# Rescheduled operand preparation for the two blocked feed-forward down projections (`Halves` and `blocks`)

A Trainium2 kernel in Tile, reviewed for correctness before it was run.

## The reference

~~~python
import math
import jax, jax.numpy as jnp
from jax import lax
import numpy as np
D_MODEL = 1024
BATCH = 1
SEQ = 512
DEPTH = 1
CHUNK = 64
N_HEADS = 16
N_KV_HEADS = 4
HEAD_DIM = 64
WINDOW = 128
WINDOW_CHUNKS = WINDOW // CHUNK
N_BUCKETS = 32
MAX_DISTANCE = 128
LRU_WIDTH = D_MODEL
LRU_BLOCKS = 16
LRU_BLOCK = LRU_WIDTH // LRU_BLOCKS
CONV_WIDTH = 4
LRU_C = 8.0
D_FF = 2816
RMS_EPS = 1e-6
Q_W = N_HEADS * HEAD_DIM
KV_W = N_KV_HEADS * HEAD_DIM
IN_W = Q_W + 2 * KV_W + 2 * LRU_WIDTH
N_BRANCHES = 2
NEG_INF = -1e30
kernel_name = "hybrid_rglru_swa_sink_macaron"
def rms_norm(x, g):
    xf = x.astype(jnp.float32)
    y = xf * lax.rsqrt(jnp.mean(xf * xf, axis=-1, keepdims=True) + RMS_EPS)
    return (y * g.astype(jnp.float32)).astype(x.dtype)
def swiglu(x, w1, w3, w2):
    return (jax.nn.silu(x @ w1) * (x @ w3)) @ w2
def t5_bucket(rel):
    nb = N_BUCKETS // 2
    max_exact = nb // 2
    ret = jnp.where(rel > 0, nb, 0)
    n = jnp.abs(rel)
    nf = jnp.maximum(n, 1).astype(jnp.float32)
    large = max_exact + (jnp.log(nf / max_exact) / math.log(MAX_DISTANCE / max_exact)
                         * (nb - max_exact)).astype(jnp.int32)
    large = jnp.minimum(large, nb - 1)
    return ret + jnp.where(n < max_exact, n, large)
def band_rel_bias(table):
    kb = (WINDOW_CHUNKS + 1) * CHUNK
    i = jnp.arange(CHUNK)[:, None]
    j = jnp.arange(kb)[None, :]
    buckets = t5_bucket(j - WINDOW_CHUNKS * CHUNK - i)
    return jnp.transpose(table[buckets], (2, 0, 1))
def causal_conv(x, w, b):
    s = x.shape[1]
    xp = jnp.pad(x, ((0, 0), (CONV_WIDTH - 1, 0), (0, 0)))
    y = b
    for tap in range(CONV_WIDTH):
        y = y + xp[:, tap:tap + s] * w[tap]
    return y
def rg_lru(x, wa, ba, wx, bx, lam):
    b, s, _ = x.shape
    xf = x.astype(jnp.float32)
    xb = xf.reshape(b, s, LRU_BLOCKS, LRU_BLOCK)
    r = jax.nn.sigmoid(jnp.einsum('bshi,hij->bshj', xb, wa.astype(jnp.float32)).reshape(b, s, LRU_WIDTH) + ba)
    ig = jax.nn.sigmoid(jnp.einsum('bshi,hij->bshj', xb, wx.astype(jnp.float32)).reshape(b, s, LRU_WIDTH) + bx)
    log_a = -LRU_C * r * jax.nn.softplus(-lam.astype(jnp.float32))
    a = jnp.exp(log_a)
    u = jnp.sqrt(-jnp.expm1(2.0 * log_a)) * (ig * xf)
    def combine(c1, c2):
        a1, b1 = c1
        a2, b2 = c2
        return a1 * a2, a2 * b1 + b2
    _, h = lax.associative_scan(combine, (a, u), axis=1)
    return h.astype(x.dtype)
def swa_sink_attention(q, k, v, sinks, bias):
    b, s, _ = q.shape
    nc = s // CHUNK
    kb = (WINDOW_CHUNKS + 1) * CHUNK
    rep = N_HEADS // N_KV_HEADS
    qc = q.reshape(b, nc, CHUNK, N_KV_HEADS, rep, HEAD_DIM)
    pad = ((0, 0), (WINDOW_CHUNKS * CHUNK, 0), (0, 0))
    kp = jnp.pad(k, pad).reshape(b, nc + WINDOW_CHUNKS, CHUNK, N_KV_HEADS, HEAD_DIM)
    vp = jnp.pad(v, pad).reshape(b, nc + WINDOW_CHUNKS, CHUNK, N_KV_HEADS, HEAD_DIM)
    kband = jnp.concatenate([kp[:, w:w + nc] for w in range(WINDOW_CHUNKS + 1)], axis=2)
    vband = jnp.concatenate([vp[:, w:w + nc] for w in range(WINDOW_CHUNKS + 1)], axis=2)
    sc = jnp.einsum('bnqgrd,bnkgd->bngrqk', qc, kband).astype(jnp.float32) * (HEAD_DIM ** -0.5)
    sc = sc + bias.astype(jnp.float32).reshape(N_KV_HEADS, rep, CHUNK, kb)
    key_chunk = jnp.arange(nc)[:, None] - WINDOW_CHUNKS + jnp.arange(kb)[None, :] // CHUNK
    valid = key_chunk >= 0
    sc = jnp.where(valid[None, :, None, None, None, :], sc, NEG_INF)
    sink = jnp.broadcast_to(sinks.astype(jnp.float32).reshape(1, 1, N_KV_HEADS, rep, 1, 1),
                            sc.shape[:-1] + (1,))
    p = jax.nn.softmax(jnp.concatenate([sc, sink], axis=-1), axis=-1)[..., :-1]
    o = jnp.einsum('bngrqk,bnkgd->bnqgrd', p.astype(vband.dtype), vband)
    return o.reshape(b, s, Q_W)
def setup_inputs(seed: int = 0) -> dict:
    key = jax.random.key(seed)
    ks = jax.random.split(key, 32)
    f32 = jnp.float32
    L, D = DEPTH, D_MODEL
    def nrm(k, shape, scale):
        return jax.random.normal(k, shape, f32) * scale
    def gain(k):
        return 1.0 + 0.05 * jax.random.normal(k, (L, D), f32)
    a0 = jax.random.uniform(ks[10], (L, LRU_WIDTH), f32, 0.9, 0.999)
    return {
        "x": jax.random.normal(ks[0], (BATCH, SEQ, D), f32),
        "ffn1_pre_g": gain(ks[1]),
        "ffn1_w1": nrm(ks[2], (L, D, D_FF), D ** -0.5),
        "ffn1_w3": nrm(ks[3], (L, D, D_FF), D ** -0.5),
        "ffn1_w2": nrm(ks[4], (L, D_FF, D), D_FF ** -0.5),
        "ffn1_post_g": gain(ks[5]),
        "mix_pre_g": gain(ks[6]),
        "w_in": nrm(ks[7], (L, D, IN_W), D ** -0.5),
        "conv_w": nrm(ks[8], (L, CONV_WIDTH, LRU_WIDTH), CONV_WIDTH ** -0.5),
        "conv_b": nrm(ks[9], (L, LRU_WIDTH), 0.02),
        "rg_a_w": nrm(ks[11], (L, LRU_BLOCKS, LRU_BLOCK, LRU_BLOCK), LRU_BLOCK ** -0.5),
        "rg_a_b": nrm(ks[12], (L, LRU_WIDTH), 0.1),
        "rg_x_w": nrm(ks[13], (L, LRU_BLOCKS, LRU_BLOCK, LRU_BLOCK), LRU_BLOCK ** -0.5),
        "rg_x_b": nrm(ks[14], (L, LRU_WIDTH), 0.1),
        "lru_lambda": jnp.log(a0) - jnp.log1p(-a0),
        "w_lru_out": nrm(ks[15], (L, LRU_WIDTH, D), LRU_WIDTH ** -0.5),
        "attn_sinks": nrm(ks[16], (L, N_HEADS), 0.5),
        "rel_bias": nrm(ks[17], (N_BUCKETS, N_HEADS), 0.5),
        "w_attn_out": nrm(ks[18], (L, Q_W, D), Q_W ** -0.5),
        "w_gate": nrm(ks[19], (L, D, N_BRANCHES * D), D ** -0.5),
        "b_gate": nrm(ks[20], (L, N_BRANCHES * D), 0.1),
        "w_o": nrm(ks[21], (L, D, D), D ** -0.5),
        "mix_post_g": gain(ks[22]),
        "ffn2_pre_g": gain(ks[23]),
        "ffn2_w1": nrm(ks[24], (L, D, D_FF), D ** -0.5),
        "ffn2_w3": nrm(ks[25], (L, D, D_FF), D ** -0.5),
        "ffn2_w2": nrm(ks[26], (L, D_FF, D), D_FF ** -0.5),
        "ffn2_post_g": gain(ks[27]),
    }
def reference(x, ffn1_pre_g, ffn1_w1, ffn1_w3, ffn1_w2, ffn1_post_g, mix_pre_g, w_in, conv_w, conv_b,
              rg_a_w, rg_a_b, rg_x_w, rg_x_b, lru_lambda, w_lru_out, attn_sinks, rel_bias, w_attn_out,
              w_gate, b_gate, w_o, mix_post_g, ffn2_pre_g, ffn2_w1, ffn2_w3, ffn2_w2, ffn2_post_g):
    b, s, d = x.shape
    bias = band_rel_bias(rel_bias)
    splits = [Q_W, Q_W + KV_W, Q_W + 2 * KV_W, Q_W + 2 * KV_W + LRU_WIDTH]
    h = x
    for l in range(DEPTH):
        f = swiglu(rms_norm(h, ffn1_pre_g[l]), ffn1_w1[l], ffn1_w3[l], ffn1_w2[l])
        h = h + 0.5 * rms_norm(f, ffn1_post_g[l])
        u = rms_norm(h, mix_pre_g[l])
        q, k, v, xr, xg = jnp.split(u @ w_in[l], splits, axis=-1)
        xr = causal_conv(xr, conv_w[l], conv_b[l])
        hr = rg_lru(xr, rg_a_w[l], rg_a_b[l], rg_x_w[l], rg_x_b[l], lru_lambda[l])
        y_a = (hr * jax.nn.gelu(xg)) @ w_lru_out[l]
        y_b = swa_sink_attention(q, k, v, attn_sinks[l], bias) @ w_attn_out[l]
        g = jax.nn.sigmoid(u @ w_gate[l] + b_gate[l]).reshape(b, s, N_BRANCHES, d)
        merged = g[:, :, 0] * y_a + g[:, :, 1] * y_b
        h = h + rms_norm(merged @ w_o[l], mix_post_g[l])
        f = swiglu(rms_norm(h, ffn2_pre_g[l]), ffn2_w1[l], ffn2_w3[l], ffn2_w2[l])
        h = h + 0.5 * rms_norm(f, ffn2_post_g[l])
    return h
_drawn_inputs = setup_inputs
def setup_inputs(seed=0):
    import zlib
    import numpy as np
    out = dict(_drawn_inputs(seed))
    spreads = {}
    factors = {'rg_a_b': 3.773, 'attn_sinks': 8.0, 'ffn2_post_g': 3.935}
    for name, (base, spread) in spreads.items():
        noise = np.random.default_rng([zlib.crc32(name.encode()), seed]).standard_normal(out[name].shape)
        drawn = base * np.exp(spread * noise) if base else spread * noise
        out[name] = __import__('jax').numpy.asarray(drawn.astype(out[name].dtype))
    for name, factor in factors.items():
        out[name] = (out[name] * factor).astype(out[name].dtype)
    return out
~~~

## The kernel before

This version passed the check below.

Parts that the change does not touch are left out, as marked.

~~~python
from contextlib import ExitStack
import numpy as np
import concourse.bass as bass
import concourse.tile as tile
from concourse import mybir
from concourse._compat import with_exitstack
from concourse.masks import make_identity
F32 = mybir.dt.float32
F32R = mybir.dt.float32r
AF = mybir.ActivationFunctionType
ALU = mybir.AluOpType
P = 128
SEQ = 512
D = 1024
KT = D // P
D_FF = 2816
FT = D_FF // P
NT = SEQ // P
N_HEADS = 16
N_KV = 4
HD = 64
N_BUCKETS = 32
EPS = 1e-6
NEG = -1e30
NREL = 383
V_CW, V_CB, V_BA, V_BX, V_LAM, V_BG, V_G1, V_SINK, V_N = 0, 32, 40, 48, 56, 64, 80, 88, 104
def _onehot():
    oh = np.zeros((N_BUCKETS, NREL + 1), np.float32)
    for c in range(NREL):
# ... lines 30 to 33 left out
        else:
            b = 8
            while b < 15 and n * n >= 64 << (b - 7):
                b += 1
        oh[b + (16 if rel > 0 else 0), c] = 1.0
    return oh
@with_exitstack
def hybrid_layer(ctx: ExitStack, tc: tile.TileContext, a: dict, out: bass.AP):
    nc = tc.nc
    act, dve, pool, pe, sp = nc.scalar, nc.vector, nc.gpsimd, nc.tensor, nc.sync
    cp = ctx.enter_context(tc.tile_pool(name="cp", bufs=1))
    sm = ctx.enter_context(tc.tile_pool(name="sm", bufs=4))
    sb = ctx.enter_context(tc.tile_pool(name="sb", bufs=NSLOT))
    pp = ctx.enter_context(tc.tile_pool(name="pp", bufs=8, space=bass.MemoryType.PSUM))
    uid = [0]
    def slot(shape, dt=F32, name="s"):
        uid[0] += 1
        return sb.tile(shape, dt, tag="slot", name=f"{name}_{uid[0]}")
    def bank(name="ps"):
        uid[0] += 1
        return pp.tile([P, 512], F32, tag="ps", name=f"{name}_{uid[0]}")
    def small(w, name="m", bufs=4):
        uid[0] += 1
        return sm.tile([P, w], F32, tag=f"sm{w}", name=f"{name}_{uid[0]}", bufs={1: 11, 4: 12}.get(w, bufs))
    def f32(ap):
        return ap.bitcast(F32)
    ident = cp.tile([P, P], F32, name="ident")
    vec = cp.tile([P, V_N], F32, name="vec")
    chalf = cp.tile([P, KT], F32, name="chalf")
    cneg = cp.tile([P, KT], F32, name="cneg")
    bhalf = cp.tile([P, 4 * KT + 8], F32, name="bhalf")
    bxh = cp.tile([P, 2, KT], F32, name="bxh")
    veps = cp.tile([P, NT], F32, name="veps")
    cp.tile([P, 168], F32, name="gap")
    sm.tile([P, 240], F32, name="gap2", bufs=1)
    uT = cp.tile([P, 2, KT, SEQ], F32R, name="uT")
# ... lines 70 to 124 left out
    def split_to(n):
        while st["split"] < min(n, len(order)) and st["split"] not in paired:
            k = st["split"]
            dma_to(k + 1)
# ... lines 129 to 155 left out
    def point(flush=False):
        now[0] += 1
        while True:
            first = min((d[0] for d in due), default=None)
            if first is None or (first > now[0] and not flush):
                return
            item = min(d for d in due if d[0] == first) if flush else min((d for d in due if d[0] <= now[0]), key=lambda d: d[1:])
# ... lines 163 to 167 left out
    def mm_feat(ps, w, c0=0, c1=SEQ, xh=None, xl=None, ks=range(KT)):
        wh, wl = w
        for k in ks:
            s = slice(k * P, (k + 1) * P)
            h_ = uT[:, 0, k, c0:c1] if xh is None else xh[k][:, c0:c1]
            l_ = uT[:, 1, k, c0:c1] if xl is None else xl[k][:, c0:c1]
            pe.matmul(ps[:, c0:c1], wh[:, s], h_, start=k == 0 and c0 == 0, stop=False, skip_group_check=True)
            pe.matmul(ps[:, c0:c1], wl[:, s], h_, start=False, stop=False, skip_group_check=True)
            pe.matmul(ps[:, c0:c1], wh[:, s], l_, start=False, stop=k == KT - 1, skip_group_check=True)
            if c1 - c0 == SEQ and k % 4 == 3:
                point()
    def unit(nm, i, **kw):
# ... lines 180 to 191 left out
    NEWT = -0.5 * D**0.5
# ... lines 193 to 217 left out
    def post_norm(acc, t, gpost, scale, dst, after=None, last=False, eps=D * EPS, mid=None, part=None, ns=(0, 1)):
# ... lines 219 to 223 left out
        for j, n in enumerate(ns):
            c, x, o = cs[n], acc[n], part and part[n]
            if o is not None:
                dve.tensor_tensor(out=o, in0=x, in1=o, op=ALU.add)
# ... lines 228 to 287 left out
    def tok_gemm(nm, xs, n, R, gpost_name, scale, gpre_name, first, x_to=None, xf=None, spill=False, then=None, eps=None, pre=None):
        F = n - R
# ... lines 290 to 300 left out
            both = min(2, F)
            for k in range(both):
                x_to(k + 1)
                w[k] = get(nm, k, ahead=both - k + 1)
            for tt in ((0, 1), (2, 3)):
                for k in range(both):
                    for t in tt:
                        mm_tok(accs(t), xs[k], t, w[k], k == 0, False)
                        if t % 2:
                            point()
            for k in range(both, F):
                x_to(k + 2)
                w[k] = get(nm, k, ahead=2 + (R - 2) * (k + 1) // F)
                for t in range(NT):
                    mm_tok(accs(t), xs[k], t, w[k], k == 0, False)
                    if t % 2:
                        point()
        point(True)
        tail = list(pre.hid.seq) if pre else list(range(F, n))
        for i, k in enumerate(tail):
            x_to(F + i + 1)
            w[k] = get(nm, k, ahead=max(0, len(tail) - 1 - i), rawahead=2)
        gpost = bcast(gpost_name)
        gpre = bcast(gpre_name) if gpre_name else None
        if gpre_name:
            pool.tensor_scalar(out=gpre, in0=gpre, scalar1=NEWT, scalar2=None, op0=ALU.mult)
        us, trs = {}, {}
        ep = lambda t: D * EPS if eps is None else eps[:, t : t + 1]
        split_to(st["get"] + len(first))
        dma_to(st["split"] + 2)
        for t in range(NT):
            for n_ in range(2):
                for k in tail:
                    new = k == tail[0] and (t > 1 and n_ == 1 if pre else k == 0)
                    mm_tok(accs(t), xs[k], t, w[k], new, k == tail[-1], (n_,), bool(pre))
            if not gpre_name:
                o = slot([P, D], name="o")
                def store(nn, c, t=t, o=o):
                    sp.dma_start(out=out[t * P : (t + 1) * P, c], in_=o[:, c])
                post_norm(acc[t], t, gpost, scale * NEWT, o, store, t == NT - 1, part=pre and pre.part(t))
                continue
            if t == NT - 1:
                break
            if t >= 1:
                trs[t - 1] = transpose_mm(us[t - 1])
            if t == NT - 2:
                transpose_out(trs[t - 1], t - 1)
            us[t] = norms(acc[t], t, gpost, scale, gpre, spill, ep(t), part=pre and pre.part(t))
            if t == 1:
                transpose_out(trs[t - 1], t - 1, xf)
        if not gpre_name:
            return
        t = NT - 1
        ws, bs = [], []
        def start(ks=range(KT)):
            i = len(bs)
            ws.append(get(*first[i], ahead=len(first) - 1 - i, rawahead=2))
            bs.append(bank("f"))
            if i < len(first) - 1:
                mm_feat(bs[i], ws[i], 0, 256, ks=ks)
        def between():
            transpose_out(trs[t - 1], t - 1, parts=(0,))
            transpose_xf(trs[t - 2], t - 2, xf, (0,))
        start(range(3))
        trs[t - 1] = transpose_mm(us[t - 1])
        mm_feat(bs[0], ws[0], 0, 256, ks=range(3, KT))
        us[t] = norms(acc[t], t, gpost, scale, gpre, spill, ep(t), between, pre and pre.part(t))
        transpose_out(trs[t - 1], t - 1, parts=(1,))
        transpose_xf(trs[t - 2], t - 2, xf, (1,))
        start()
        start(range(1))
        trs[t] = transpose_mm(us[t])
        transpose_out(trs[t], t)
        transpose_xf(trs[t - 1], t - 1, xf)
        transpose_xf(trs[t], t, xf)
        if then:
            then()
        k0, k1 = range(KT // 2), range(KT // 2, KT)
        mm_feat(bs[2], ws[2], 0, 256, ks=k0[1:])
        start()
        get_ahead()
        mm_feat(bs[0], ws[0], 256, 512)
        mm_feat(bs[1], ws[1], 256, 512)
        mm_feat(bs[2], ws[2], 256, 512, ks=k0)
        mm_feat(bs[2], ws[2], ks=k1)
        mm_feat(bs[3], ws[3])
        return bs
    def get_ahead():
        split_to(st["get"] + 2)
        dma_to(st["split"] + 3)
    def silu_mul(ps1, ps3, t=None, out=None):
        t = t or slot([P, 2, SEQ], name="sw")
        act.activation(t[:, 0, :], ps1, AF.Silu)
        out = t[:, 1, :] if out is None else out
        dve.tensor_tensor(out=out, in0=ps3, in1=t[:, 0, :], op=ALU.mult)
        return out
    class Hidden:
        def __init__(self, seq):
            self.seq, self.f, self.t, self.done, self.eo = seq, {}, {}, 0, {}
        def place(self, f, own=None):
            if f in self.seq:
                return own
            g = f // 4
            if g not in self.eo:
                self.eo[g] = [slot([P, 2, SEQ], name="hEO") for _ in range(2)]
            return self.eo[g][f % 2][:, f // 2 % 2, :]
        def to(self, n):
            while self.done < min(n, len(self.seq)) and self.seq[self.done] in self.f:
                k = self.seq[self.done]
                hT = slot([P, 2, SEQ], F32R, name="hT")
                split2(hT[:, 0, :], hT[:, 1, :], self.f.pop(k))
                self.t[k] = hT
                self.done += 1
        def __getitem__(self, k):
            return self.t[k]
    class Halves:
        OPERANDS = {"m1": ("b11", 0, 0), "m2": ("b21", 1, 0), "m5": ("b12", 0, 1), "m6": ("b22", 0, 0), "m7": ("b11", 0, 1),
                    "m3": ("b22", 1, 0), "m4": ("b21", 1, 1)}
        BANK = {"m1": "bu", "m6": "bu", "m7": "bu", "m4": "bu", "m5": "bx", "m3": "bx", "m2": "bc"}
        def __init__(self, nm, hid, hooks, gs, names):
            self.nm, self.hid, self.hooks, self.gs, self.names = nm, hid, hooks, gs, names
            self.G = G = len(gs)
            self.loads = [(b, i) for bs in (("b11", "b12"), ("b22", "b21")) for i in range(G) for b in bs]
            if G > 4:
                self.loads[2 * G :] = [(b, i) for b in ("b22", "b21") for i in range(G)]
            self.cast_at = names.index("m3") * G - 5
            self.raw, self.ops, self.loaded, self.ready = {}, {}, 0, 0
            self.bank, self.c, self.accs, self.cast, self.did = {}, {}, {}, {}, set()
        def src(self, b, i):
            src = a[self.nm]
            row = (4 * self.gs[i] + int(b[1]) - 1) * P
            return bass.AP(tensor=src.tensor, offset=src.offset + row * D + 512 * (int(b[2]) - 1), ap=[[D, P], [2 * P * D, 2], [1, 512]])
        def load(self, n):
            while self.loaded < min(n, len(self.loads)):
                b, i = self.loads[self.loaded]
                self.raw[b, i] = slot([P, 2, 512], name=f"raw_{self.nm}")
                sp.dma_start(out=self.raw[b, i], in_=self.src(b, i))
                self.loaded += 1
        def x(self, i, odd, half):
            return self.hid.eo[self.gs[i]][odd][:, :, half * 256 : half * 256 + 256]
        def T(self, o, p, q, i):
            dve.tensor_tensor(out=self.raw[o, i], in0=self.raw[p, i], in1=self.raw[q, i], op=ALU.subtract)
        def S(self, o, p, q, i, op=ALU.subtract):
            dve.tensor_tensor(out=self.x(i, *o), in0=self.x(i, *p), in1=self.x(i, *q), op=op)
        def t2(self, i):
            self.T("b22", "b22", "b12", i)
            del self.raw["b12", i]
        def t1(self, i):
            if ("t", i) not in self.did:
                self.did.add(("t", i))
                self.T("b12", "b12", "b11", i)
        def s1(self, i):
            if ("s", i) not in self.did:
                self.did.add(("s", i))
                self.S((0, 1), (0, 1), (1, 1), i, ALU.add)
        def sums(self, m, i):
            if m == "m1":
                self.t1(i)
                self.s1(i)
            elif m == "m5":
                if i < T2_EARLY:
                    self.t2(i)
                self.S((0, 0), (0, 1), (0, 0), i)
            elif m == "m2":
                if i >= T2_EARLY:
                    self.t2(i)
                self.T("b11", "b22", "b11", i)
                self.S((1, 0), (1, 0), (0, 0), i)
            elif m == "m6":
                self.S((0, 1), (1, 1), (0, 0), i)
                if self.G > 4:
                    self.T("b21", "b21", "b22", i)
                    del self.raw["b22", i]
            elif m == "m7":
                if self.G == 4:
                    self.T("b21", "b21", "b22", i)
                    del self.raw["b22", i]
                del self.raw["b11", i]
            elif m == "m4":
                del self.raw["b21", i]
        def prep(self, n, load=True):
            G = self.G
            while self.ready < min(n, 7 * G):
                u = self.ready
                self.ready += 1
                m, i = self.names[u // G], u % G
                if load:
                    self.load(min(4 * G, 2 * G + (u if u >= U_SLOTS else u == 3) if G > 4 else 2 * G + 1 + u))
                b, odd, half = self.OPERANDS[m]
                again = m == "m3" and G > 4
                hi = self.cast.pop(i) if m == "m3" and not again else slot([P, 2, 512], F32R, name="whi")
                lo = slot([P, 2, 512], F32R, name="wlo")
                if u < U_SLOTS:
                    xs = slot([P, 2, 2, 256], F32R, name="hx")
                else:
                    xs = uT[:, :, (u + 1) % 8, :].rearrange("p e (j c) -> p e j c", j=2)
                if again:
                    split2(hi, lo, self.cast.pop(i))
                elif m == "m3":
                    act.activation(lo, f32(hi), AF.Copy, scale=-1.0)
                    pool.dma_start(out=lo, in_=self.src(b, i), accum_op=ALU.add)
                else:
                    src = self.raw[b, i]
                    act.activation(hi, src, AF.Copy)
                    if m == "m2":
                        act.activation(lo, src, AF.Copy, scale=-1.0)
                        pool.dma_start(out=lo, in_=self.src(b, i), accum_op=ALU.add)
                    elif G > 4 and (m, i) in BY_ADD:
                        act.activation(lo, f32(hi), AF.Copy, scale=-1.0)
                        pool.dma_start(out=lo, in_=src, accum_op=ALU.add)
                    else:
                        dve.tensor_tensor(out=lo, in0=src, in1=f32(hi), op=ALU.subtract)
                split2(xs[:, 0, :, :], xs[:, 1, :, :], self.x(i, odd, half))
                self.ops[u] = hi, lo, xs
                if self.cast_at <= u < self.cast_at + G:
                    n = u - self.cast_at
                    if G > 4:
                        self.cast[n] = slot([P, 2, 512], name=f"raw_{self.nm}")
                        sp.dma_start(out=self.cast[n], in_=self.src("b22", n))
                    else:
                        self.cast[n] = slot([P, 2, 512], F32R, name="whi")
                        pool.dma_start(out=self.cast[n], in_=self.src("b22", n))
                self.sums(m, i)
        def unit(self, u, ts=(0, 1)):
            m, i = self.names[u // self.G], u % self.G
            key = self.BANK[m]
            start = key not in self.bank
            if start:
                self.bank[key] = [bank("hw") for _ in range(2)]
            hi, lo, xs = self.ops[u]
            if ts[-1] == 1:
                del self.ops[u]
            for j in range(2):
                for t in ts:
                    ps, c = self.bank[key][t], slice(t * P, (t + 1) * P)
                    pe.matmul(ps, xs[:, 0, j, c], hi[:, j, :], start=start and j == 0, stop=False, skip_group_check=True)
                    pe.matmul(ps, xs[:, 0, j, c], lo[:, j, :], start=False, stop=False, skip_group_check=True)
                    pe.matmul(ps, xs[:, 1, j, c], hi[:, j, :], start=False, stop=i == self.G - 1, skip_group_check=True)
        def out(self, m):
            k, b = {"m1": ("q1", "bu"), "m5": ("q5", "bx"), "m6": ("u", "bu"), "m7": ("q5", "bu")}[m]
            if m != "m7":
                self.c[k] = slot([P, 2, 512], name="hc")
            for t, ps in enumerate(self.bank[b]):
                o = self.c[k][:, t, :]
                if m == "m7":
                    dve.tensor_tensor(out=o, in0=ps, in1=o, op=ALU.add)
                else:
                    act.activation(o, ps, AF.Copy)
        def part(self, t):
            if t < 2:
                return [self.c["q1"][:, t, :], self.c["u"][:, t, :]]
            return [None, self.c["q5"][:, t - 2, :]]
        def step(self, u, ts=(0, 1)):
            self.prep(u + LEAD)
            for fn in self.hooks.get(u, ()):
                fn()
            self.unit(u, ts)
            m = self.names[u // self.G]
            if u % self.G == self.G - 1 and m in ("m1", "m5", "m6", "m7"):
                later(0, lambda: self.out(m), 0)
            point()
        def run(self):
            for u in range(7 * self.G):
                self.step(u)
            self.hid.eo.clear()
            for t in range(NT):
                n0 = self.bank["bc" if t < 2 else "bu"][t % 2]
                self.accs[t] = [n0, self.bank["bx"][t] if t < 2 else bank("acc")]
            self.bank.clear()
    def blocks(nm, hid, pairs, late, h_src, gs, names, marks):
        hooks = {u: [] for u in range(7 * len(gs))}
        def tail_tile(n):
            hid.to(n + 1)
            split_to(st["get"] + n + 1)
        def h_back(t):
            h[t] = slot([P, D], name="h")
            sp.dma_start(out=h[t], in_=h_src(t))
        for at_, fn in zip(marks, (lambda n: dma_to(st["get"] + n + 1), tail_tile, h_back)):
            for n, u in enumerate(at_):
                hooks[u].append(lambda n=n, fn=fn: fn(n))
        half = Halves(nm, hid, hooks, gs, names)
        pairs.more = lambda n: half.load((LOAD_PAIRS if len(gs) == 4 else LOAD_B)[n])
        ahead = lambda: half.prep(min(half.ready + 1, U_SLOTS))
        end = len(pairs.jobs) - 1
        late[end, 1], late[end, 2 if pairs.R is None else 3] = [ahead], [ahead]
        if pairs.R is None:
            late[end - 4, 1] = [lambda i=i: half.s1(i) for i in range(len(gs) - 1)]
            late[end - 3, 1] = [lambda: half.load(6)]
            late[end - 2, 1] = [lambda i=i: half.t1(i) for i in range(3)]
            late[end - 1, 2] = [lambda: half.prep(1, False)]
            late[end, 1] = []
        pairs.run(ahead, late)
        return half
    def last_gemm(nm, hid, half, gpost_name, scale):
        tail, G, w = list(hid.seq), half.G, {}
        gpost = []
        half.hooks[GPOST_AT].append(lambda: gpost.append(bcast(gpost_name)))
        for u in range(5 * G):
            half.step(u)
        for i, k in enumerate(tail):
            w[k] = get(nm, k, ahead=len(tail) - 1 - i, rawahead=0)
        acc = {t: [half.bank["bc"][t], half.bank["bx"][t]] for t in range(2)}
        def classical(t, n, new=False):
            for k in tail:
                mm_tok(acc[t], hid[k], t, w[k], new and k == tail[0], k == tail[-1], (n,), True)
        def norm(t, ns, last=False):
            o = slot([P, D], name="o")
            def store(nn, c):
                sp.dma_start(out=out[t * P : (t + 1) * P, c], in_=o[:, c])
            post_norm(acc[t], t, gpost[0], scale * NEWT, o, store, last, part=half.part(t), ns=ns)
        for t in range(2):
            for n in range(2):
                classical(t, n)
        half.prep(5 * G + LEAD + 3)
        norm(0, (0, 1))
        for u in range(5 * G, 6 * G):
            half.step(u)
        for t in range(2, 4):
            acc[t] = [half.bank["bu"][t - 2], bank("acc")]
            classical(t, 1, True)
        norm(1, (0, 1))
        for t in range(2, 4):
            for u in range(6 * G, 7 * G):
                half.step(u, (t - 2,))
            classical(t, 0)
            norm(t, (1, 0), t == 3)
    QH = 4 * P
    def mm_s(wa, x, ps, more=False, mark=True):
        wh, wl = wa
        for k in range(4):
            s = slice(k * P, (k + 1) * P)
            xh, xl = x(0, k), x(1, k)
            first = k == 0 and not more
            pe.matmul(ps, wh[:, s], xh, start=first, stop=False, skip_group_check=True)
            pe.matmul(ps, wl[:, s], xh, start=False, stop=False, skip_group_check=True)
            pe.matmul(ps, wh[:, s], xl, start=False, stop=k == 3, skip_group_check=True)
        if mark:
            point()
    class Pairs:
        def __init__(self, names, f0, f1, X, hid=None, R=None):
            self.R, self.more = R, None
            self.jobs = [(nm, f) for f in range(f0, f1, 2) for nm in names]
            self.na, self.X, self.hid = names[0], X, hid
            self.k0 = order.index((self.na, f0))
            self.w, self.c1, self.ready = {}, {}, set()
        def raws(self, m):
            k, more = self.k0 + 2 * len(self.jobs), max(0, m + 1 - len(self.jobs))
            dma_to(min(self.k0 + 2 * m + 2, k) + (0 if self.more else more))
            if self.more and more:
                self.more(more)
        def prep(self, m, i, eng=None):
            if m >= len(self.jobs) or (m, i) in self.ready:
                return
            self.ready.add((m, i))
            k = self.k0 + 2 * m
            if i == 0:
                if k not in loaded or k + 1 not in loaded:
                    self.raws(m)
                s12, s34 = slot([P, 2 * QH], name="S12"), slot([P, 2 * QH], name="S34")
                self.w[m] = {"r": (raws.pop(k), raws.pop(k + 1)), "s": (s12, s34)}
            W = self.w[m]
            (ra, rb), (s12, s34) = W["r"], W["s"]
            a11, a12, a21, a22 = ra[:, :QH], ra[:, QH:], rb[:, :QH], rb[:, QH:]
            def both(src, w=2 * QH):
                hi = slot([P, w], F32R, name="whi")
                lo = slot([P, w], F32R, name="wlo")
                split2(hi, lo, src)
                return hi, lo
            def halves(p, a, b):
                W[a] = p[0][:, :QH], p[1][:, :QH]
                W[b] = p[0][:, QH:], p[1][:, QH:]
            def sums34(e):
                e.tensor_tensor(out=s34[:, QH:], in0=a12, in1=s12[:, QH:], op=ALU.subtract)
                e.tensor_tensor(out=s34[:, :QH], in0=a11, in1=a21, op=ALU.subtract)
            if i == 0:
                e = eng or pool
                e.tensor_tensor(out=s12[:, :QH], in0=a21, in1=a22, op=ALU.add)
                e.tensor_tensor(out=s12[:, QH:], in0=s12[:, :QH], in1=a11, op=ALU.subtract)
                if self.R is None:
                    sums34(e)
            elif i == 1:
                halves(both(ra), "a11", "a12")
            elif i == 2:
                if self.R is not None:
                    sums34(dve)
                halves(both(s12), "s1", "s2")
            elif i == 3:
                halves(both(s34), "s3", "s4")
            elif i == 4:
                t = slot([P, 2, QH], F32R, name="w22")
                split2(t[:, 0, :], t[:, 1, :], a22)
                W["a22"] = t[:, 0, :], t[:, 1, :]
            if all((m, x) in self.ready for x in range(5)):
                del W["r"], W["s"]
        def run(self, tail, hooks={}):
            X = self.X
            assert st["get"] == st["split"] == self.k0, (st, self.k0)
            st["get"] = st["split"] = self.k0 + 2 * len(self.jobs)
            last = silu = lambda: None
            for n, (nm, f) in enumerate(self.jobs):
                W = self.w.pop(n)
                first = nm == self.na
                tmp = slot([P, 4, 256], name="ct")
                q1, q5, u, v = (tmp[:, i, :] for i in range(4))
                c = slot([P, 2, SEQ], name="cc")
                if first:
                    self.c1[f] = c
                bu, bx, bc = (bank("c")[:, :256] for _ in range(3))
                at = lambda i: [f() for f in hooks.get((n, i), ())]
                mm_s(W["a11"], X["b11"], bu)
                act.activation(q1, bu, AF.Copy)
                at(1)
                mm_s(W["s1"], X["t1"], bx)
                act.activation(q5, bx, AF.Copy)
                at(2)
                if self.R is not None:
                    self.prep(n + 1, 1)
                silu = last() or silu
                self.prep(n + 1, 1)
                mm_s(W["s2"], X["t2"], bu, True)
                del W["s1"], W["s2"]
                act.activation(u, bu, AF.Copy)
                at(3)
# ... lines 724 to 758 left out
                def last(W=W, bu=bu, c=c, f=f, first=first):
                    mm_s(W.pop("a22"), X["t4"], bu, True)
                    if first and self.R is not None:
                        act.activation(c[:, 1, :256], bu, AF.Copy)
                        dve.tensor_tensor(out=c, in0=c, in1=self.R, op=ALU.mult)
# ... lines 764 to 772 left out
    class GeluPairs(Pairs):
        def run(self, scans, yh, yl, tail, between):
            X, end = self.X, len(self.jobs) - 1
            assert st["get"] == st["split"] == self.k0, (st, self.k0)
            st["get"] = st["split"] = self.k0 + 2 * len(self.jobs)
# ... lines 778 to 780 left out
            for n, (nm, f) in enumerate(self.jobs):
                W = self.w.pop(n)
# ... lines 783 to 787 left out
                act.activation(q1, bu, AF.Copy)
                mm_s(W["s1"], X["t1"], bx)
                act.activation(q5, bx, AF.Copy)
                self.prep(n + 1, 1)
# ... lines 792 to 797 left out
                def c11():
                    mm_s(W["a12"], X["b21"], bc)
                    dve.tensor_tensor(out=c[:, 0, :256], in0=bc, in1=q1, op=ALU.add)
                if n < end:
                    c11()
                mm_s(W["s4"], X["b22"], bx, True)
                dve.tensor_tensor(out=c[:, 0, 256:], in0=bx, in1=u, op=ALU.add)
                parts()
                self.prep(n + 1, 3)
                if n == end:
                    tail()
                mm_s(W["s3"], X["t3"], bu, True)
                act.activation(v, bu, AF.Copy)
                dve.tensor_tensor(out=c[:, 1, 256:], in0=v, in1=q5, op=ALU.add)
                if n == end:
                    c11()
                gelu(c[:, 0, :])
                if n < end:
                    self.prep(n + 1, 4)
                    self.prep(n + 2, 0)
# ... lines 818 to 832 left out
    class GatePairs(Pairs):
        def run(self, gz, bias, tail):
            X, end = self.X, len(self.jobs) - 1
            assert st["get"] == st["split"] == self.k0, (st, self.k0)
            st["get"] = st["split"] = self.k0 + 2 * len(self.jobs)
            last = lambda: None
            for n, (nm, f) in enumerate(self.jobs):
                W = self.w[n]
# ... lines 841 to 847 left out
                act.activation(q1, bu, AF.Copy)
                mm_s(W["s1"], X["t1"], bx, mark=False)
                act.activation(q5, bx, AF.Copy)
                self.prep(n + 1, 1)
                last()
                def c11():
                    mm_s(W["a12"], X["b21"], bc, mark=False)
                    del W["a11"], W["a12"]
                    dve.tensor_tensor(out=c[:, 0, :256], in0=bc, in1=q1, op=ALU.add)
                if n < end:
                    c11()
                mm_s(W["s2"], X["t2"], bu, True)
                del W["s1"], W["s2"]
                act.activation(u, bu, AF.Copy)
                self.prep(n + 1, 2)
                mm_s(W["s4"], X["b22"], bx, True)
                dve.tensor_tensor(out=c[:, 0, 256:], in0=bx, in1=u, op=ALU.add)
                self.prep(n + 1, 3)
                if n == end:
                    tail()
                mm_s(W["s3"], X["t3"], bu, True, mark=False)
                del W["s3"], W["s4"]
                act.activation(v, bu, AF.Copy)
                dve.tensor_tensor(out=c[:, 1, 256:], in0=v, in1=q5, op=ALU.add)
                if n == end:
                    c11()
                gate(c[:, 0, :], 0, 0, SEQ)
                if n < end:
                    self.prep(n + 1, 4)
                    self.prep(n + 2, 0)
# ... lines 878 to 884 left out
    NS = 3
# ... lines 886 to 962 left out
    tiny_r = [sm.tile([P, NT], F32R, tag="smr", name=f"rn{n}", bufs=2) for n in range(2)]
# ... lines 964 to 1076 left out
    P_ = pairs_a.prep
# ... lines 1078 to 1096 left out
    tg.clear()
    late = {(0, 1): [lambda: keep(2 * NC1 - 1)], (1, 1): [bias_in], (2, 3): [bias_parts], (3, 1): [bias_rows]}
    for i in range(P // 16):
        late[4 + i, 1] = [lambda i=i: bias_spread(i)]
    late[12, 1], late[13, 1] = [softplus_exp], [softplus_ratio]
    late[13, 3], late[14, 2] = [lambda: softplus_terms((13, 11, 9))], [lambda: softplus_terms((7, 5))]
    late[15, 2], late[16, 2] = [lambda: softplus_terms((3, 1))], [softplus_out]
    h.clear()
    half = blocks("w2a", hid, pairs_a, late, lambda t: a["x"][t * P : (t + 1) * P, :], GS_A, NAMES_A, MARKS_A)
    X1 = pairs_a = late = None
    for fn, at_ in zip((gate_kept, silu_kept, swiglu_kept), KEPT_AT):
        for f, u in zip(range(NG, NC1), at_):
# ... lines 1109 to 1204 left out
    for o_, p_, q_ in (((0, 0), (0, 1), (0, 0)), ((0, 1), (1, 1), (0, 1)), ((1, 1), (1, 1), (0, 0)), ((1, 0), (1, 0), (1, 1))):
        pool.tensor_tensor(out=xf[o_], in0=xf[p_], in1=xf[q_], op=ALU.subtract)
    for n, (key, o_) in enumerate((("t1", (0, 0)), ("t3", (0, 1)), ("t2", (1, 1)), ("t4", (1, 0)))):
        later(T_AT[0][n], lambda key=key, o_=o_: t_hi(key, xf[o_]), 3)
        later(T_AT[1][n], lambda key=key, o_=o_: t_lo(key, xf.pop(o_)), 3)
# ... lines 1210 to 1233 left out
    KS = {}
# ... lines 1235 to 1265 left out
    QS = {}
# ... lines 1267 to 1278 left out
    point(True)
    spills = {1: ("t1", "t2"), 2: ("t3", "t4")}
    pairs_g.run(scans, yh, yl, lambda: split_to(st["split"] + 1), lambda n: [t_spill(key) for key in spills.get(n, ())])
    X3 = pairs_g = None
# ... lines 1283 to 1331 left out
    def att_t(g, j):
        pt = at.pop((g, j))
        kts = (0, 1) if j else (1,)
        PH = slot([P, 2, 512], F32R, name="PH")
        PL = slot([P, 2, 512], F32R, name="PL")
# ... lines 1337 to 1373 left out
    def emit_step(n):
        g, j = steps[n]
        if j == 0 and g + 1 < N_KV:
            bias_load(g + 1)
        att_s(g, j)
# ... lines 1379 to 1435 left out
    def operands():
# ... lines 1437 to 1439 left out
        dve.tensor_tensor(out=t[0], in0=xf[0, 1], in1=xf[0, 0], op=ALU.subtract)
        X2["t1"] = to_slots(t[0])
        dve.tensor_tensor(out=t[1], in0=xf[1, 1], in1=t[0], op=ALU.subtract)
        X2["t2"] = to_slots(t[1])
# ... lines 1444 to 1453 left out
    del bs
    late = {(0, 1): [lambda: X2.update(t4=to_uT(tn[3], 0, 1)), tn.clear]}
    pairs_b.prep(1, 1)
    half = blocks("w2b", hid, pairs_b, late, lambda t: h_scr[t], GS_B, NAMES_B, MARKS_B)
    X2 = pairs_b = None
    last_gemm("w2b", hid, half, "ffn2_post_g", 0.5)
CONV_AT = (0, 1, 2, 4, 5, 6, 8, 10)
RG_AT = (3, 5, 7, 9, 11, 13, 15, 17)
WARM = 18
ATT_STEP = 2.2
ATT_LAG = (1, 1, 4, 1, 3, 1)
RG_LAG = 2
DECAY_AT = (9, 10, 13, 14, 17, 18, 21, 22)
SCAN_AT = (23,) * 8
SCAN_LAG = (1, 2, 3, 4, 5, 6, 7, 8)
T_AT = (3, 4, 5, 6), (4, 5, 6, 7)
RAW_AT = (18, 27)
PREP_AT = (22, 27, 29, 31, 33)
PREP_1 = 30
NSLOT = 42
WGP = 14
GP_AT = ((0, 36), (1, 38), (2, 39), (3, 40), (4, 42))
GRAW_AT = (29, 30)
TB_AT = (34, 35, 36, 37)
BY_DMA = {("wg", i) for i in range(2)}
BY_POOL = {("wg", i) for i in range(2, 8)} | {("wk", 0), ("wk", 1)}
TAIL_A = (0, 1, 20, 21, 2, 3)
KEPT_AT = (18, 19), (21, 22), (22, 23)
LEAD = 5
U_SLOTS = 4
LOAD_PAIRS = (0, 4, 6, 8)
LOAD_B = (0, 6, 8, 10)
BY_ADD = {("m6", 3), ("m6", 4), ("m4", 1), ("m4", 2)}
GS_A = (1, 2, 3, 4)
NAMES_A = ("m1", "m5", "m2", "m6", "m7", "m3", "m4")
MARKS_A = (14, 16, 18, 20, 22, 24), (16, 18, 20, 22, 24, 26), (24, 25, 26, 27)
TAIL_B = (20, 21)
GS_B = (0, 1, 2, 3, 4)
NAMES_B = ("m1", "m5", "m2", "m6", "m3", "m7", "m4")
MARKS_B = (17, 18), (20, 22), (21, 22, 27, 29)
GPOST_AT = 22
T2_EARLY = 3
RO = 6
NC1 = 4
NG = 2
# ... lines 1499 to 1504 left out
def kernel(**inputs):
# ... lines 1506 to 1533 left out
    for name, v in host.items():
        v = np.ascontiguousarray(v)
        arrays[f"in_{name}_dram"] = v
        aps[name] = nc.dram_tensor(f"in_{name}_dram", v.shape, mybir.dt.from_np(v.dtype), kind="ExternalInput").ap()
    out = nc.dram_tensor("out_0_dram", (SEQ, D), F32, kind="ExternalOutput").ap()
# ... lines 1539 to 1544 left out
~~~

## The change

The change evens out Vector-engine and DMA work around the seven-product block multiplications by `w2a` and `w2b`. In the five-group layer the second load of `b22` starts two units later, and the low part of the fifth `m2` operand comes from a Vector subtraction instead of an accumulating DMA. One early weight difference, `t1(2)`, returns to its normal place in `sums`. In the other layer the first two activation sums, `s1(0)` and `s1(1)`, move forward into the up-projection jobs, as soon as their hidden groups are complete.

~~~diff
--- before.py
+++ after.py
@@ -422,9 +422,9 @@
             self.G = G = len(gs)
             self.loads = [(b, i) for bs in (("b11", "b12"), ("b22", "b21")) for i in range(G) for b in bs]
             if G > 4:
                 self.loads[2 * G :] = [(b, i) for b in ("b22", "b21") for i in range(G)]
-            self.cast_at = names.index("m3") * G - 5
+            self.cast_at = names.index("m3") * G - (5 if G == 4 else 3)
             self.raw, self.ops, self.loaded, self.ready = {}, {}, 0, 0
             self.bank, self.c, self.accs, self.cast, self.did = {}, {}, {}, {}, set()
         def src(self, b, i):
             src = a[self.nm]
@@ -501,9 +501,9 @@
                     pool.dma_start(out=lo, in_=self.src(b, i), accum_op=ALU.add)
                 else:
                     src = self.raw[b, i]
                     act.activation(hi, src, AF.Copy)
-                    if m == "m2":
+                    if m == "m2" and i < 4:
                         act.activation(lo, src, AF.Copy, scale=-1.0)
                         pool.dma_start(out=lo, in_=self.src(b, i), accum_op=ALU.add)
                     elif G > 4 and (m, i) in BY_ADD:
                         act.activation(lo, f32(hi), AF.Copy, scale=-1.0)
@@ -585,11 +585,14 @@
         late[end, 1], late[end, 2 if pairs.R is None else 3] = [ahead], [ahead]
         if pairs.R is None:
             late[end - 4, 1] = [lambda i=i: half.s1(i) for i in range(len(gs) - 1)]
             late[end - 3, 1] = [lambda: half.load(6)]
-            late[end - 2, 1] = [lambda i=i: half.t1(i) for i in range(3)]
+            late[end - 2, 1] = [lambda i=i: half.t1(i) for i in range(2)]
             late[end - 1, 2] = [lambda: half.prep(1, False)]
             late[end, 1] = []
+        else:
+            late[5, 1] = [lambda: half.s1(0)]
+            late[9, 1] = [lambda: half.s1(1)]
         pairs.run(ahead, late)
         return half
     def last_gemm(nm, hid, half, gpost_name, scale):
         tail, G, w = list(hid.seq), half.G, {}
~~~

## The check

The check is the build for the chip, then a run in the instruction-level simulator with its race detector on. The run must end, and the outputs must be finite and agree with the reference within bounds. The ways it can end:

A. it passes
B. a data race: two accesses to the same memory (SBUF, PSUM or DRAM) that nothing orders, a PSUM bank conflict among them
C. a semaphore race: a wait that different increments can meet, or an increment or clear that is not ordered with a wait and can change what the wait sees
D. deadlock or hang: instructions wait on each other for ever, whether the build finds the cycle, the simulator stops, or the run times out
E. NaN or inf turns up in an output or on the way
F. wrong values: finite, but they differ from the reference by more than the check allows
G. a read of memory that was never written or still holds another tile's data, or an access out of bounds
H. the build refuses the kernel: no space, an operand or instruction that the hardware rules do not allow, or a check of the builder such as low-precision accumulation
I. the chip stops the program with an error

## The review, before the run

**`cast_at`.** For G = 5, `names.index("m3")` is 4, so the casts move from preps 15..19 to 17..21. The m3 preps are 20..24. `cast.pop(i)` runs at 20+i and cast i is made at 17+i, so each load precedes its use by three preps. Slots are taken later than before, so pressure does not rise. G = 4 keeps 15. Safe.

**`m2` with i = 4.** This happens only for G = 5. `("m2", 4)` is not in `BY_ADD`, so `lo = src - f32(hi)` runs on VectorE. `src` is `raw["b21", 4]`, which is first overwritten by `self.T("b21", "b21", "b22", i)` in m6's sums, later in the code. VectorE computes in fp32 internally (the Trainium skill, "VectorE: DVE Perf Modes"), so the residual matches the accumulate path. Safe.

**`t1` over `range(2)`.** `sums("m1", 2)` calls `self.t1(2)`, and `did` prevents a double subtraction. m5, which reads `b12`, is prepared after all m1 preps. Safe.

**Early `s1`: which layer takes the `else`?** `pairs.R` scales only the gate half (`if first and self.R is not None`). That leaves a per-token factor that `veps` and `eps[:, t : t + 1]` can absorb in the first layer's post norm. `last_gemm` uses the default `D * EPS`, and the second layer's input is already normalised by `norms`. So R belongs to pairs_a.

Key positions agree. With f0 = 4 and 18 jobs, `end` is 17. If pairs_a took the `R is None` branch, `late[end - 4, 1]` would have replaced `late[13, 1]` (`softplus_ratio`), and `late[end - 1, 2]` would have replaced `late[16, 2]` (`softplus_out`). The earlier version passed, so pairs_a takes the `else`.

**Data readiness of `s1`.** Group 1 is f = 4..7. Its last up-projection job is 3, whose `last` runs in job 4, so (5, 1) is after it. Group 2 ends with job 7, so (9, 1) is after it. The two-job lag matches the existing `s1(3)` call of the other layer. `did` stops a second sum. The data order is sound.

**The hook table: least trust.** `late` is a dictionary with one list per key, and the new lines assign:

`late[5, 1] = [lambda: half.s1(0)]`
`late[9, 1] = [lambda: half.s1(1)]`

The caller has already filled these keys:

`for i in range(P // 16): late[4 + i, 1] = [lambda i=i: bias_spread(i)]`

`P // 16` is 8, so the keys are (4, 1) through (11, 1). Key (5, 1) held `bias_spread(1)` and key (9, 1) held `bias_spread(5)`. Assignment replaces these lists instead of extending them. `at` calls only what `hooks.get((n, i), ())` returns, and no other call to `bias_spread` is visible. Two of the eight pieces of the relative-bias table are never produced.

The body of `bias_spread` is left out. Its count suggests eight pieces of 16 rows over 128 partitions, probably into scratch that `bias_load(g + 1)` reads per KV group. Pieces 1 and 5 would be rows 16..31 and 80..95. Nothing orders a producer before those reads, because the producer no longer exists.

If the scratch is DRAM, as the separate `bias_load` suggests, the missing rows hold the simulator's NaN fill. They are loaded, added to scores, and pass through the exponent and row sum. Rows with NaN scores give NaN attention, which reaches `y_b`, `merged` and the output. If the target is a recycled SBUF slot, the same omission becomes a refused read of stale bytes.

**Others.** No semaphore or PSUM bank is named in the changed lines. The changed `s1`, `t1` and `m2` operations are ordered by dependencies on their tiles. No new slot is allocated, so a new slot cycle is unlikely. Operand shapes are unchanged.

The doubt that remains is whether the missing pieces show first as NaN or as a flagged unwritten read.

Chances: A 6%, B 1%, C 1%, D 3%, E 51%, F 6%, G 30%, H 1%, I 1%.
Forecast: E.

## The result

The version produced NaN or inf.

~~~text
NonfiniteError: bias_scr_293 has 8192 nan elements, 25%
~~~

## The repair

A later version passed the same check. Against the failing version:

~~~diff
--- before.py
+++ after.py
@@ -584,20 +584,20 @@
         end = len(pairs.jobs) - 1
         late[end, 1], late[end, 2 if pairs.R is None else 3] = [ahead], [ahead]
         if pairs.R is None:
             late[end - 4, 1] = [lambda i=i: half.s1(i) for i in range(len(gs) - 1)]
             late[end - 3, 1] = [lambda: half.load(6)]
             late[end - 2, 1] = [lambda i=i: half.t1(i) for i in range(2)]
             late[end - 1, 2] = [lambda: half.prep(1, False)]
             late[end, 1] = []
         else:
-            late[5, 1] = [lambda: half.s1(0)]
-            late[9, 1] = [lambda: half.s1(1)]
+            late[5, 1].append(lambda: half.s1(0))
+            late[9, 1].append(lambda: half.s1(1))
         pairs.run(ahead, late)
         return half
     def last_gemm(nm, hid, half, gpost_name, scale):
         tail, G, w = list(hid.seq), half.G, {}
         gpost = []
         half.hooks[GPOST_AT].append(lambda: gpost.append(bcast(gpost_name)))
         for u in range(5 * G):
             half.step(u)
         for i, k in enumerate(tail):
~~~

## Why

**The fault.** The `else` branch added in `blocks` stores new lists under two keys of `late`:

`late[5, 1] = [lambda: half.s1(0)]`
`late[9, 1] = [lambda: half.s1(1)]`

The caller had already filled both keys:

`for i in range(P // 16):`
`late[4 + i, 1] = [lambda i=i: bias_spread(i)]`

`P // 16` is 8, so this loop fills (4, 1) to (11, 1). Key (5, 1) is 4 + 1 and held `bias_spread(1)`. Key (9, 1) is 4 + 5 and held `bias_spread(5)`. Assigning to a dictionary key drops the old list. `Pairs.run` calls only what the table holds, through `at = lambda i: [f() for f in hooks.get((n, i), ())]`, so those two calls were never emitted into the program.

**Which call takes the branch.** The repair settles it. The table for `pairs_b` is a literal whose only key is `(0, 1)`, and before the branch `blocks` adds only keys of the one job `end`, so at least one of the two appends would raise a key error there. The repaired version passed, so `pairs_b` does not take the `else`. The table with keys (5, 1) and (9, 1) belongs to `pairs_a`.

**From the dropped calls to the message.** Two of eight pieces are missing, which is 25%. The tool reports 8192 NaN elements as 25%, so the whole that it counted is about 32768 elements. If the eight pieces are equal, each has about 4096, and two of them make the 8192. The simulator fills unwritten memory with NaN, and the two missing pieces keep that fill. The build had no complaint to make: each remaining instruction is legal, and a Python callback that is never called leaves nothing to inspect.

**The repair.** Its two lines replace the assignment by `.append`. At (5, 1) the list becomes `bias_spread(1)` followed by `half.s1(0)`, and at (9, 1) `bias_spread(5)` followed by `half.s1(1)`. All eight pieces are emitted again, and the early activation sums stay where the change put them. This is a cure: the missing work is restored, and nothing is masked.

**Unrelated lines.** The later `cast_at` for five groups, the condition `if m == "m2" and i < 4`, and `range(2)` for the early `t1` calls are not touched by the repair, and the repaired version passed with them. The early `s1` sums are sound too. Only the way they were entered in the table was wrong.

**What is not settled.** The body of `bias_spread` is left out, so it is not shown whether it writes `bias_scr` directly or through an intermediate, whether the scratch is in DRAM or SBUF, or which bias rows each piece covers. The message names the scratch itself, so how far the NaN travelled towards the output is not shown either.

## On a chip

It would do harm on a chip too, since no instruction produces two eighths of the bias scratch, and whatever bytes lay there would be taken for relative-position biases, if attention reads the scratch as its name suggests. This rests on the code, where the two calls are gone; the NaN itself is the simulator's fill, and what a chip would hold in that memory is not shown.

## The review in hindsight

The forecast was right, and so was the cause. The deciding step was to write out the keys of the caller's loop: "`P // 16` is 8, so the keys are (4, 1) through (11, 1). Key (5, 1) held `bias_spread(1)` and key (9, 1) held `bias_spread(5)`." Two of eight pieces lost agrees with the 25% in the message.

The step that made this binding was to work out which layer takes the `else`, from the per-token factor `R` and from the keys that the other branch would have replaced in a version that had passed. The repair bears it out.

Two details went beyond the evidence. The review suggested that the missing pieces were "rows 16..31 and 80..95", and, on the condition that the scratch is DRAM, followed the NaN through attention to the output. The layout of the scratch is not shown, and the tool stopped at `bias_scr_293`. The rest of the change was cleared, and the repaired version confirms that.

## What to carry to other kernels

When a change adds work to a table of hooks by assigning to a key, list every key that the callers have already filled, loop by loop, and compare. An assignment that is harmless for one caller's table can delete another caller's work. A deleted hook need not break the build; here the build passed and the loss showed as unwritten memory. When part of a buffer is NaN, compare the fraction with the number of pieces that fill it: here 25% was two of eight.
